# A change to a kernel

A Trainium2 kernel in raw Bass for eight cores. Each change is traced through the code before it is run; then its result is given, and at the end why.

## The inputs

From the reference program:

~~~python
D_MODEL = 2048
BATCH = 1
SEQ = 256
DEPTH = 1
CHUNK = 64
SSD_EXPAND = 2
SSD_D_INNER = SSD_EXPAND * D_MODEL
SSD_HEAD_DIM = 64
SSD_HEADS = SSD_D_INNER // SSD_HEAD_DIM
SSD_GROUPS = 8
SSD_HEADS_PER_GROUP = SSD_HEADS // SSD_GROUPS
SSD_STATE = 128
SSD_CONV = 4
SSD_CONV_DIM = SSD_D_INNER + 2 * SSD_GROUPS * SSD_STATE
SSD_NORM_GROUP = SSD_D_INNER // SSD_GROUPS
ATT_HEAD_DIM = 64
ATT_Q_HEADS = D_MODEL // ATT_HEAD_DIM
ATT_KV_HEADS = 8
ATT_GROUP = ATT_Q_HEADS // ATT_KV_HEADS
ATT_Q_WIDTH = ATT_Q_HEADS * ATT_HEAD_DIM
ATT_KV_WIDTH = ATT_KV_HEADS * ATT_HEAD_DIM
ATT_WINDOW = 128
WINDOW_CHUNKS = ATT_WINDOW // CHUNK
ATT_SCALE = ATT_HEAD_DIM ** -0.5
FFN_HIDDEN = -(-8 * D_MODEL // (3 * 256)) * 256
DEEPNORM_ALPHA = (2 * DEPTH) ** 0.25
DEEPNORM_BETA = (8 * DEPTH) ** -0.25
LN_EPS = 1e-5
RMS_EPS = 1e-5
IN_WIDTHS = (SSD_D_INNER, SSD_CONV_DIM, SSD_HEADS, ATT_Q_WIDTH, ATT_KV_WIDTH, ATT_KV_WIDTH, D_MODEL, D_MODEL)
N_IN = int(sum(IN_WIDTHS))
def setup_inputs(seed: int = 0) -> dict:
    key = jax.random.key(seed)
    ks = jax.random.split(key, 24)
    def nrm(k, shape, scale):
        return jax.random.normal(k, shape, F32) * scale
    x = jax.random.normal(ks[0], (BATCH, SEQ, D_MODEL), F32)
    w_in = nrm(ks[1], (DEPTH, D_MODEL, N_IN), D_MODEL ** -0.5)
    conv_w = nrm(ks[2], (DEPTH, SSD_CONV, SSD_CONV_DIM), SSD_CONV ** -0.5)
    conv_b = nrm(ks[3], (DEPTH, SSD_CONV_DIM), 0.02)
    dt0 = jnp.exp(jax.random.uniform(ks[4], (DEPTH, SSD_HEADS), F32, math.log(1e-3), math.log(1e-1)))
    dt_bias = dt0 + jnp.log(-jnp.expm1(-dt0))
    a_log = jnp.log(jax.random.uniform(ks[5], (DEPTH, SSD_HEADS), F32, 1.0, 16.0))
    d_skip = 1.0 + nrm(ks[6], (DEPTH, SSD_HEADS), 0.02)
    ssd_norm_w = 1.0 + nrm(ks[7], (DEPTH, SSD_D_INNER), 0.02)
    sinks = nrm(ks[8], (DEPTH, ATT_Q_HEADS), 1.0)
    w_pa = nrm(ks[9], (DEPTH, SSD_D_INNER, D_MODEL), SSD_D_INNER ** -0.5)
    w_pb = nrm(ks[10], (DEPTH, ATT_Q_WIDTH, D_MODEL), ATT_Q_WIDTH ** -0.5)
    w_o = nrm(ks[11], (DEPTH, D_MODEL, D_MODEL), DEEPNORM_BETA * D_MODEL ** -0.5)
    ln1_g = 1.0 + nrm(ks[12], (DEPTH, D_MODEL), 0.02)
    ln1_b = nrm(ks[13], (DEPTH, D_MODEL), 0.02)
    w_gu = nrm(ks[14], (DEPTH, D_MODEL, 2 * FFN_HIDDEN), D_MODEL ** -0.5)
    w_down = nrm(ks[15], (DEPTH, FFN_HIDDEN, D_MODEL), DEEPNORM_BETA * FFN_HIDDEN ** -0.5)
    ln2_g = 1.0 + nrm(ks[16], (DEPTH, D_MODEL), 0.02)
    ln2_b = nrm(ks[17], (DEPTH, D_MODEL), 0.02)
    return {"x": x, "w_in": w_in, "conv_w": conv_w, "conv_b": conv_b, "dt_bias": dt_bias,
            "a_log": a_log, "d_skip": d_skip, "ssd_norm_w": ssd_norm_w, "sinks": sinks,
            "w_pa": w_pa, "w_pb": w_pb, "w_o": w_o, "ln1_g": ln1_g, "ln1_b": ln1_b,
            "w_gu": w_gu, "w_down": w_down, "ln2_g": ln2_g, "ln2_b": ln2_b}
def setup_inputs(seed=0):
    import zlib
    import numpy as np
    out = dict(_drawn_inputs(seed))
    spreads = {}
    factors = {'conv_b': 7.481,
     'd_skip': 8.0,
     'ssd_norm_w': 8.0,
     'sinks': 56.905,
     'ln1_g': 2.783,
     'ln1_b': 2.667,
     'ln2_g': 8.444,
     'ln2_b': 8.216,
     'w_pb': 2.898}
    for name, (base, spread) in spreads.items():
        noise = np.random.default_rng([zlib.crc32(name.encode()), seed]).standard_normal(out[name].shape)
        drawn = base * np.exp(spread * noise) if base else spread * noise
        out[name] = __import__('jax').numpy.asarray(drawn.astype(out[name].dtype))
    for name, factor in factors.items():
        out[name] = (out[name] * factor).astype(out[name].dtype)
    return out
~~~

## The kernel

This version passes the check below. Parts that the changes do not touch are left out, as marked.

~~~python
from contextlib import ExitStack
import numpy as np
import concourse.bass as bass
from concourse import mybir
F32 = mybir.dt.float32
F32R = mybir.dt.float32r
ACT = mybir.ActivationFunctionType
ALU = mybir.AluOpType
AX = mybir.AxisListType
P = 128
CORES = 8
D_MODEL = 2048
SEQ = 256
OWN = SEQ // CORES
QUADS = P // OWN
QUAD_W = D_MODEL // QUADS
SSD_INNER = 2 * D_MODEL
SSD_HEADS = 64
SSD_GROUPS = 8
GROUP_HEADS = SSD_HEADS // SSD_GROUPS
SSD_STATE = 128
HEAD_DIM = 64
GROUP_W = SSD_INNER // SSD_GROUPS
CONV_TAPS = 4
CONV_DIM = SSD_INNER + 2 * SSD_GROUPS * SSD_STATE
Q_HEADS = 32
KV_HEADS = 8
KV_PAIRS = KV_HEADS // 2
ATT_CHUNK = 64
KEYS = 2 * ATT_CHUNK
KV_WIDTH = KV_HEADS * HEAD_DIM
FFN_HIDDEN = -(-8 * D_MODEL // (3 * 256)) * 256
HIDDEN_Q = FFN_HIDDEN // QUADS
HIDDEN_ROUNDS = [512, 512, HIDDEN_Q - 1024]
ALPHA = 2 ** 0.25
ATT_SCALE = HEAD_DIM ** -0.5
LN_EPS = 1e-5
RMS_EPS = 1e-5
Z_COL = 0
XS_COL = SSD_INNER
B_COL = XS_COL + SSD_INNER
C_COL = B_COL + SSD_GROUPS * SSD_STATE
DT_COL = Z_COL + SSD_INNER + CONV_DIM
Q_COL = DT_COL + SSD_HEADS
K_COL = Q_COL + Q_HEADS * HEAD_DIM
V_COL = K_COL + KV_WIDTH
GA_COL = V_COL + KV_WIDTH
GB_COL = GA_COL + D_MODEL
KT = D_MODEL // P
KT_H = FFN_HIDDEN // P
H_BLOCKS = HIDDEN_Q // P
CHUNK = 2048
RING = 10 * CHUNK
LOAD = 2 * CHUNK
LANDINGS = 12
TAIL = 15
IN_FLIGHT = 2 * LOAD
TURNS = 3
FEATS = 6
HALF = CHUNK // 2
DT_HALF = (KT // 2 + 1) * SSD_HEADS
REACH = CONV_TAPS - 1
FIRST_LIGHTS = 6
LIGHTS_PER_GROUP = 12
W_Q, W_Z0, W_Z1, W_GA, W_GB, W_PB, W_PA, W_O, W_GU, W_DOWN = 0, 1, 2, 3, 4, 5, 6, 7, 8, 14
WIDE_TILES = [KT] * 6 + [2 * KT, KT] + [KT] * 6 + [KT_H + 1]
K_PAST, K_WIN, K_QSUM, K_SEL, K_KEYS = 0, 128, 256, 384, 512
K_TRI, K_CAUSAL, K_DIAG, K_VALID = 640, 672, 736, 768
K_WIDTH = 770
F_CONV = 0
F_BIAS = F_CONV + SSD_GROUPS * FEATS * CONV_TAPS
F_NORM = F_BIAS + SSD_GROUPS * FEATS
F_WIDTH = F_NORM + 2 * KT
PACK = K_WIDTH + F_WIDTH + KT * (REACH + OWN)
R_DT, R_ALOG, R_SKIP = KV_HEADS, KV_HEADS + SSD_HEADS, KV_HEADS + 2 * SSD_HEADS
R_SMALL = KV_HEADS + 3 * SSD_HEADS
def schedule():
    steps, count = [], {"chunk": 0, "turn": 0}
    def add(kind, *details, chunk=False, turns=0):
        c = t = None
        if chunk:
            c = count["chunk"]
            count["chunk"] += 1
        if turns:
            t = count["turn"]
            count["turn"] += turns
        steps.append((kind, c, t, details))
    wide = [(w, k) for w, n in enumerate(WIDE_TILES) for k in range(n)]
    at = [0]
    def lights(n):
        for w, k in wide[at[0]:at[0] + n]:
            add("wide", w, k, chunk=True)
        at[0] += n
# ... lines 94 to 142 left out
            lights(upto - LIGHTS_PER_GROUP * f // FEATS)
    rest = W_PA * KT + KT - at[0]
    for f in range(3):
        for kind, details, turns in extra[SSD_GROUPS, f]:
            add(kind, *details, turns=turns)
        lights(rest // 3 if f < 2 else rest - 2 * (rest // 3))
    lights(KT)
    add("merge", turns=1)
    add("ln_params", turns=4)
    lights(KT)
    add("norm", 0, turns=2)
    add("x1_turn", turns=1)
    for r in range(len(HIDDEN_ROUNDS)):
        lights(2 * KT)
        add("h_turn", r, turns=1)
    lights(KT_H + 1)
    add("norm", 1, turns=2)
    assert at[0] == len(wide)
    return steps
def chunk_cols(kind, details):
    if kind == "dt":
        return 2 * DT_HALF
    if kind == "wide":
        w, k = details
        if W_GU <= w < W_DOWN:
            return QUADS * HIDDEN_ROUNDS[(w - W_GU) // 2]
        if w == W_DOWN and k >= KT_H - 1:
            return HALF
    return CHUNK
def load_plan(chunk_steps):
    cols = [chunk_cols(kind, details) for kind, c, t, details in chunk_steps]
    total = len(cols)
    lone = {total - 3, total - 2, total - 1}
    loads, held, chunk, at, begin = [], [], 0, 0, 0
    while chunk < total:
        ring, most = RING, LOAD
        end = chunk + 1
        while (chunk not in lone and end < total and end not in lone and sum(cols[chunk:end + 1]) <= most):
            end += 1
        width = sum(cols[chunk:end])
        if at + width > ring:
            at = 0
        free = max([last for lo, hi, last in held if lo < at + width and hi > at], default=0)
        loads.append((chunk, end, at, width, free, begin))
        held.append((at, at + width, end))
        begin += P * width
        at += width
        chunk = end
    places = []
    for n, (first, end, at, width, free, begin) in enumerate(loads):
        assert n < LANDINGS or free >= loads[n - LANDINGS][1]
        for c in range(first, end):
            places.append((n, at + sum(cols[first:c]), cols[c]))
    return loads, places
def hybrid_trunk(nc, a, out):
    steps = schedule()
    turn_of = {(kind,) + details: t for kind, c, t, details in steps if t is not None}
    chunk_steps = [s for s in steps if s[1] is not None]
    chunk_of = {(kind,) + details: c for kind, c, t, details in chunk_steps}
    loads, places = load_plan(chunk_steps)
    with ExitStack() as ctx:
        def sem(name):
            return ctx.enter_context(nc.semaphore(name))
        place = [(nc.sbuf_base + 63) // 64 * 64]
        def sbuf(name, *shape, dtype=F32, at=None):
            size = 4 * int(np.prod(shape))
            offset = place[0] if at is None else at[0]
            (place if at is None else at)[0] = offset + (size + 31) // 32 * 32
            assert offset + size <= nc.sbuf_usable_end, name
            return nc.alloc_sbuf_tensor_at(name + "_sb", [P, *shape], dtype, offset=offset)
# ... lines 213 to 222 left out
        cst, feat = pack[:, 0:K_WIDTH], pack[:, K_WIDTH:K_WIDTH + F_WIDTH]
# ... lines 224 to 226 left out
        after = sbuf("after", P)
        alpha_eye = sbuf("alpha_eye", P)
        rows = sbuf("rows", R_SMALL)
# ... lines 230 to 274 left out
        x1 = sbuf("x1", QUAD_W, at=mixer_only)
        x1_t = sbuf("x1_t", QUADS, P, at=mixer_only)
        gate_h = sbuf("gate_h", 512, at=mixer_only)
        hidden = sbuf("hidden", HIDDEN_Q, at=mixer_only)
        hidden_t = sbuf("hidden_t", H_BLOCKS, P, at=mixer_only)
        assert mixer_only[0] <= mixer_end
        quad_halves = sbuf("quad_halves", nc.vector.BN_STATS_DIM)
        quad_stat = sbuf("quad_stat", nc.vector.BN_AGGR_DIM)
        row_stat = sbuf("row_stat", 2)
        quad_dev = sbuf("quad_dev", 1)
        ln_rstd = sbuf("ln_rstd", 1)
        sqrt_warm = sbuf("sqrt_warm", 1)
        wide_ps = ctx.enter_context(nc.psum_tensor("wide_ps", [P, 2, 512], F32))
        tall_ps = ctx.enter_context(nc.psum_tensor("tall_ps", [P, 2, 512], F32))
        turn_ps = ctx.enter_context(nc.psum_tensor("turn_ps", [P, TURNS, 512], F32))
        y_ps = ctx.enter_context(nc.psum_tensor("y_ps", [P, 512], F32))[:]
        sinks = small[:, 0:KV_HEADS]
        dt_bias, a_log, d_skip = (small[:, o:o + SSD_HEADS] for o in (R_DT, R_ALOG, R_SKIP))
        rows_landed, consts_landed, params_landed = sem("rows_landed"), sem("consts_landed"), sem("params_landed")
# ... lines 294 to 298 left out
        chunk_used = sem("chunk_used")
        wide_taken = [sem(f"wide_taken{n}") for n in range(2)]
        kv_taken = sem("kv_taken")
        turn_done = sem("turn_done")
        turn_taken = [sem(f"turn_taken{n}") for n in range(TURNS)]
# ... lines 304 to 307 left out
        alog_exp, sp_arg, sp_exp, steps_ready = sem("alog_exp"), sem("sp_arg"), sem("sp_exp"), sem("steps_ready")
        own_terms_ready, seg_ready, decay_ready = sem("own_terms_ready"), sem("seg_ready"), sem("decay_ready")
        mix_ready, y_done, y_taken = sem("mix_ready"), sem("y_done"), sem("y_taken")
        y_var, y_sqrt, y_normed = sem("y_var"), sem("y_sqrt"), sem("y_normed")
        shifted, exp_done, prob_ready = sem("shifted"), sem("exp_done"), sem("prob_ready")
        merge_ready = sem("merge_ready")
        ln_quad, ln_dev, ln_sqrt = sem("ln_quad"), sem("ln_dev"), sem("ln_sqrt")
        warm_set = sem("warm_set")
        pool_step, consts_made = sem("pool_step"), sem("consts_made")
        ln_out = sem("ln_out")
        out_stored = sem("out_stored")
        dve_step = sem("dve_step")
        def wait_chunk(eng, c):
            eng.wait_ge(chunk_used, c + 1)
        def wait_landed(eng, n):
            eng.wait_ge(load_landed[n % LANDINGS], 16 * (n // LANDINGS + 1))
        def weights_of(c):
            n, at, width = places[c]
            return ring[:, at:at + width]
        def wait_wide(eng, w):
            wait_chunk(eng, chunk_of["wide", w, WIDE_TILES[w] - 1])
        def wait_turn(eng, t):
            eng.wait_ge(turn_done, t + 1)
        def wait_turn_taken(eng, t):
            eng.wait_ge(turn_taken[t % TURNS], t // TURNS + 1)
        def wait_wide_taken(eng, w):
            eng.wait_ge(wide_taken[w % 2], w // 2 + 1)
        def turn(t):
            return turn_ps[:, t % TURNS, :]
        def wide(w):
            return wide_ps[:, w % 2, :]
        split_chunks = [s for s in chunk_steps if s[0] in ("dt", "kv") or s[0] == "tall" and s[3][1] != 1]
        split_index = {(kind,) + details: n for n, (kind, c, t, details) in enumerate(split_chunks)}
        def half_columns(kind, m):
            n = DT_HALF if kind == "dt" else HALF
            return slice(n * m, n * (m + 1))
        def wait_half_free(eng, index, m):
            if index and m == 0:
                eng.wait_ge(half_used, index)
            elif index:
                wait_chunk(eng, split_chunks[index - 1][1])
        def hidden_round(r):
            return sum(HIDDEN_ROUNDS[:r]), HIDDEN_ROUNDS[r]
        block = ctx.enter_context(nc.Block())
        @block.sync
        def _(sp_eng):
            sp_eng.dma_start(rows[0:QUADS], a["rows"]).then_inc(rows_landed, 16)
            sp_eng.dma_start(pack[:], a["pack"]).then_inc(consts_landed, 16)
            params = places[chunk_of["wide", W_PA, 0]][0]
            for n, (first, end, at, width, free, begin) in enumerate(loads):
                if free:
                    sp_eng.wait_ge(chunk_used, free)
                if first >= len(places) - TAIL:
                    wait_landed(sp_eng, max(m for m in range(n - 1) if sum(loads[i][3] for i in range(m, n + 1)) > IN_FLIGHT))
                src = a["weights"][begin:begin + P * width].rearrange("(p c) -> p c", p=P)
                sp_eng.dma_start(ring[:, at:at + width], src).then_inc(load_landed[n % LANDINGS], 16)
                if n == 0:
                    sp_eng.dma_start(x_raw[:].rearrange("p n k t -> p (n k t)"), a["x_win"]).then_inc(x_landed, 16)
                if n == params:
                    sp_eng.dma_start(ln_rows[0:QUADS], a["ln_rows"]).then_inc(params_landed, 16)
            for n in range(2):
                cols = slice(QUAD_W // 2 * n, QUAD_W // 2 * (n + 1))
                sp_eng.wait_ge(ln_out, 2 + n)
                sp_eng.dma_start(out[:, cols], res[:, cols]).then_inc(out_stored, 16)
            sp_eng.wait_ge(out_stored, 32)
        @block.gpsimd
        def _(pool):
            nc.gpsimd.memset(ones[:], 1.0).then_inc(pool_step, 1)
            nc.gpsimd.memset(alpha_eye[:], ALPHA).then_inc(pool_step, 1)
            nc.gpsimd.memset(kz[:], 0.0).then_inc(kz_zeroed, 1)
            nc.gpsimd.memset(sqrt_warm[:], 1.0).then_inc(warm_set, 1)
            pool.wait_ge(pool_step, 2)
            nc.gpsimd.affine_select(ident[:], ones[:], [[-1, P]], ALU.is_equal, 0.0, base=0, channel_multiplier=1
                                    ).then_inc(consts_made, 1)
            nc.gpsimd.affine_select(after[:], ones[:], [[-1, P]], ALU.is_gt, 0.0, base=0, channel_multiplier=1
                                    ).then_inc(consts_made, 1)
            nc.gpsimd.affine_select(alpha_eye[:], alpha_eye[:], [[-1, P]], ALU.is_equal, 0.0, base=0, channel_multiplier=1
                                    ).then_inc(consts_made, 1)
        @block.tensor
        def _(pe):
            def begin_turn(t):
                if t >= TURNS:
                    wait_turn_taken(pe, t - TURNS)
            def chunk_here(c):
                wait_landed(pe, places[c][0])
                return weights_of(c)
            def turn_tiles(t, tiles):
                begin_turn(t)
                for n, tile in enumerate(tiles):
                    mm = pe.transpose(turn(t)[:, P * n:P * n + P], tile, ident[:])
                mm.then_inc(turn_done, 1)
            def stationary(w, k):
                if w < W_PB:
                    return x_own[:, k, REACH:REACH + OWN]
                if w == W_PB:
                    src, n = yatt_t, k
                elif w == W_PA:
                    return y_t[:, k // KT, k % KT, :]
                else:
                    src, n = (merged_t if w == W_O else x1_t if w < W_DOWN else hidden_t), k
                return src[:, n // QUADS, OWN * (n % QUADS):OWN * (n % QUADS) + OWN]
            def wide_chunk(c, w, k):
                last = k == WIDE_TILES[w] - 1
                if k == 0 and w >= 2:
                    wait_wide_taken(pe, w - 2)
                if w == W_PB and k == 0:
                    for u in range(2):
                        wait_turn_taken(pe, turn_of["attend", u])
                if w == W_PA and k % KT == 0:
                    wait_turn_taken(pe, turn_of["y_turn", k // KT])
                if w == W_O and k == 0:
                    wait_turn_taken(pe, turn_of["merge",])
                if w == W_GU and k == 0:
                    wait_turn_taken(pe, turn_of["x1_turn",])
                if w == W_DOWN and k == 0:
                    for r in range(len(HIDDEN_ROUNDS)):
                        wait_turn_taken(pe, turn_of["h_turn", r])
                residual = w in (W_O, W_DOWN)
                if k == 0 and w == W_O:
                    for j in range(QUADS):
                        for b in range(QUADS):
                            pe.matmul(wide(w)[OWN * j:OWN * j + OWN, P * b:P * b + P], x_own[:, QUADS * j + b, REACH:REACH + OWN],
                                      alpha_eye[:], start=b == 0, stop=False, skip_group_check=True)
                elif k == 0 and w == W_DOWN:
                    for j in range(QUADS):
                        pe.matmul(wide(w)[OWN * j:OWN * j + OWN, :], alpha_eye[:, OWN * j:OWN * (j + 1)], x1[:],
                                  start=True, stop=False)
                n = HIDDEN_ROUNDS[(w - W_GU) // 2] if W_GU <= w < W_DOWN else QUAD_W
                first = 0
                if w == W_DOWN and k >= KT_H - 1:
                    n = QUAD_W // 2
                    first, k = n * (k - KT_H + 1), KT_H - 1
                weights = chunk_here(c)
                for j in range(QUADS):
                    mm = pe.matmul(wide(w)[OWN * j:OWN * j + OWN, first:first + n], stationary(w, k), weights[:, n * j:n * j + n],
                                   start=k == 0 and not residual, stop=last, skip_group_check=w == W_O)
                mm.then_inc(chunk_used, 1)
            def split_half(m, *chunk):
                done = 2 * split_index[chunk] + m + 1
                pe.wait_ge(hi_done, done)
                pe.wait_ge(lo_done, done)
                return w_hi[:, m, :], w_lo[:, m, :]
            def split_products(bank, step, *chunk):
                for m in range(2):
# ... lines 452 to 459 left out
                    if m == 0:
                        mm.then_inc(half_used, 1)
                mm.then_inc(chunk_used, 1)
            def tall_chunk(c, g, f):
                n = FEATS * g + f
                if n < 2:
                    pe.wait_ge(kv_taken, n + 1)
                else:
                    pe.wait_ge(proj_taken, n - 1)
                bank = tall_ps[:, n % 2, :]
                if f == 1:
                    weights = chunk_here(c)
                    for k in range(KT):
                        mm = pe.matmul(bank[:, 0:3 * (REACH + OWN)], weights[:, P * k:P * k + P],
                                       x_own[:, k:k + 1, :].to_broadcast([P, 3, REACH + OWN]),
                                       start=k == 0, stop=k == KT - 1)
                    mm.then_inc(chunk_used, 1)
                    return
                split_products(bank, P, "tall", g, f)
            pe.wait_ge(rows_landed, 16)
            pe.wait_ge(consts_landed, 16)
            for kind, c, t, details in steps:
# ... lines 482 to 501 left out
                elif kind == "kv":
                    for m in range(2):
# ... lines 504 to 511 left out
                        if m == 0:
                            mm.then_inc(half_used, 1)
                    mm.then_inc(chunk_used, 1)
                elif kind == "decay_sums":
                    pe.wait_ge(steps_ready, 1)
# ... lines 517 to 519 left out
                    pe.matmul(turn(t)[:, SSD_HEADS:2 * SSD_HEADS], cst[:, K_WIN:K_WIN + P], nda[:, 1, :], start=True, stop=True
                              ).then_inc(turn_done, 1)
                elif kind == "k_turn":
                    pe.wait_ge(kv_taken, 1)
                    turn_tiles(t, [k_tm[:, P * n:P * n + P] for n in range(KV_PAIRS)])
                elif kind == "tall":
                    tall_chunk(c, *details)
                elif kind == "wide":
                    wide_chunk(c, *details)
                elif kind == "decay":
                    pe.wait_ge(own_terms_ready, details[0] + 1)
                    begin_turn(t)
                    pe.matmul(turn(t)[:, 0:GROUP_HEADS * OWN], ones[:], own_terms[:].rearrange("p h l -> p (h l)"),
                              start=True, stop=True).then_inc(turn_done, 1)
                elif kind == "scores_cb":
                    g = details[0]
                    pe.wait_ge(conv_act, FEATS * g + 2)
                    begin_turn(t)
                    for m in range(2):
                        mm = pe.matmul(turn(t)[:, OWN * m:OWN * m + OWN], b_act[:, g % 2, P * m:P * m + P], c_act[:, g % 2, :],
                                       start=True, stop=True)
                    mm.then_inc(turn_done, 1)
                elif kind == "x_turn":
                    g, f = details
# ... lines 544 to 565 left out
                elif kind == "scores":
# ... lines 567 to 570 left out
                    for n in range(4):
                        pair, odd = divmod(4 * u + n, 2)
                        mm = pe.matmul(turn(t)[:, KEYS * n:KEYS * n + KEYS], q_t[:, pair, :], kz[:, odd, pair, :],
                                       start=True, stop=True)
                    mm.then_inc(turn_done, 1)
                elif kind == "p_turn":
                    u = details[0]
                    pe.wait_ge(prob_ready, u + 1)
                    turn_tiles(t, [prob[:, 4 * u + n, :] for n in range(4)])
                elif kind == "attend":
                    u = details[0]
                    wait_turn_taken(pe, turn_of["p_turn", u])
                    begin_turn(t)
                    for n in range(4):
                        pair = (4 * u + n) // 2
                        mm = pe.matmul(turn(t)[:, P * n:P * n + P], v_tm[:, P * pair:P * pair + P], prob_t[:, 4 * u + n, :],
                                       start=True, stop=True)
                    mm.then_inc(turn_done, 1)
                elif kind == "merge":
                    pe.wait_ge(merge_ready, 1)
                    turn_tiles(t, [merged[:, P * n:P * n + P] for n in range(QUADS)])
                elif kind == "norm":
                    n = details[0]
                    for u, (ready, stat) in enumerate(((ln_quad, quad_stat), (ln_dev, quad_dev))):
                        pe.wait_ge(ready, n + 1)
                        begin_turn(t + u)
                        pe.matmul(turn(t + u)[:, 0:2 - u], cst[:, K_QSUM:K_QSUM + P], stat[:], start=True, stop=True
                                  ).then_inc(turn_done, 1)
                elif kind == "x1_turn":
                    pe.wait_ge(ln_out, 1)
                    turn_tiles(t, [x1[:, P * n:P * n + P] for n in range(QUADS)])
                elif kind == "h_turn":
                    lo, size = hidden_round(details[0])
                    wait_wide_taken(pe, W_GU + 2 * details[0] + 1)
                    turn_tiles(t, [hidden[:, lo + P * n:lo + P * n + P] for n in range(size // P)])
        @block.scalar
        def _(act):
            A = nc.scalar.activation
            for kind, c, t, details in steps:
                if kind == "small":
                    wait_turn(act, t)
                    A(small[:], turn(t)[:, 0:R_SMALL], ACT.Copy).then_inc(turn_taken[t % TURNS], 1)
                    wait_turn_taken(act, t)
                    A(exp_alog[:], a_log, ACT.Exp).then_inc(alog_exp, 1)
                elif kind == "x_split":
# ... lines 616 to 618 left out
                elif kind in ("dt_split", "kv_split", "tall_split"):
                    chunk = (kind.removesuffix("_split"),) + details
                    weights, index = weights_of(chunk_of[chunk]), split_index[chunk]
                    wait_landed(act, places[chunk_of[chunk]][0])
                    if index == 0:
                        act.wait_ge(x_lo_done, 2)
# ... lines 625 to 683 left out
                elif kind == "p_turn":
                    u = details[0]
                    wait_turn(act, t)
                    A(prob_t[:, 4 * u:4 * u + 4, :].rearrange("p a t -> p (a t)"), turn(t), ACT.Copy
                      ).then_inc(turn_taken[t % TURNS], 1)
                elif kind == "attend":
                    u = details[0]
# ... lines 691 to 693 left out
                    A(yatt_t[HEAD_DIM:P, 2 * u:2 * u + 2, :], o[HEAD_DIM:P, 1], ACT.Copy
                      ).then_inc(turn_taken[t % TURNS], 1)
                elif kind in ("merge", "x1_turn"):
                    wait_turn(act, t)
                    dst = merged_t if kind == "merge" else x1_t
                    A(dst[:].rearrange("p a t -> p (a t)"), turn(t), ACT.Copy).then_inc(turn_taken[t % TURNS], 1)
                elif kind == "norm":
                    if details[0] == 0:
                        act.wait_ge(warm_set, 1)
                    A(sqrt_warm[:], sqrt_warm[:], ACT.Sqrt)
                    wait_turn_taken(act, t + 1)
                    A(ln_rstd[:], ln_rstd[:], ACT.Sqrt).then_inc(ln_sqrt, 1)
                elif kind == "h_turn":
                    lo, size = hidden_round(details[0])
                    wait_turn(act, t)
                    A(hidden_t[:, lo // P:(lo + size) // P, :].rearrange("p a t -> p (a t)"), turn(t)[:, 0:size], ACT.Copy
                      ).then_inc(turn_taken[t % TURNS], 1)
                elif kind == "wide" and details[1] == WIDE_TILES[details[0]] - 1:
                    w = details[0]
                    if w == W_Q:
                        wait_wide(act, w)
                        A(q_sb[:], wide(w), ACT.Copy, scale=ATT_SCALE).then_inc(wide_taken[w % 2], 1)
                    elif w in (W_Z0, W_Z1):
                        wait_wide(act, w)
                        A(z_act[:, w - W_Z0, :], wide(w), ACT.Silu).then_inc(wide_taken[w % 2], 1)
                    elif w in (W_GA, W_GB):
                        wait_wide(act, w)
                        A((gate_a if w == W_GA else gate_b)[:], wide(w), ACT.Sigmoid).then_inc(wide_taken[w % 2], 1)
                    elif W_GU <= w < W_DOWN and (w - W_GU) % 2 == 0:
                        wait_wide(act, w)
# ... lines 724 to 728 left out
        def _(dve):
            V = nc.vector
            stepped = [0]
            def link(ins):
                ins.then_inc(dve_step, 1)
                stepped[0] += 1
                dve.wait_ge(dve_step, stepped[0])
            def heads(v, g):
                return v[:, :, GROUP_HEADS * g:GROUP_HEADS * g + GROUP_HEADS].unsqueeze(3).to_broadcast([P, 2, GROUP_HEADS, OWN])
# ... lines 738 to 794 left out
            def shift_scores(u, t):
                half = slice(4 * u, 4 * u + 4)
                wait_turn(dve, t)
                keys = cst[:, K_KEYS:K_KEYS + KEYS].unsqueeze(1).to_broadcast([P, 4, KEYS])
                V.tensor_tensor(prob[:, half, :], turn(t).rearrange("p (a s) -> p a s", a=4), keys, ALU.add
                                ).then_inc(turn_taken[t % TURNS], 1)
                wait_turn_taken(dve, t)
                link(V.tensor_reduce(peak[:, half], prob[:, half, :], AX.X, ALU.max))
                link(V.tensor_tensor(peak[:, half], peak[:, half], sinks[:, half], ALU.max))
                link(V.tensor_tensor(sink_d[:, half], sinks[:, half], peak[:, half], ALU.subtract))
                V.tensor_tensor(prob[:, half, :], prob[:, half, :], peak[:, half].unsqueeze(2).to_broadcast([P, 4, KEYS]), ALU.subtract
                                ).then_inc(shifted, 1)
            def normalize(u):
                half = slice(4 * u, 4 * u + 4)
                dve.wait_ge(exp_done, u + 1)
                link(V.tensor_reduce(denom[:, half], prob[:, half, :], AX.X, ALU.add))
                link(V.tensor_tensor(denom[:, half], denom[:, half], sink_d[:, half], ALU.add))
                link(V.reciprocal(denom[:, half], denom[:, half]))
                V.tensor_tensor(prob[:, half, :], prob[:, half, :], denom[:, half].unsqueeze(2).to_broadcast([P, 4, KEYS]), ALU.mult
                                ).then_inc(prob_ready, 1)
            def layer_norm(n, t):
                w = W_O if n == 0 else W_DOWN
                wait_wide(dve, w)
                wait_turn_taken(dve, turn_of["ln_params",] + 3)
                link(V.bn_stats(quad_halves[:], wide(w)))
                V.bn_aggr(quad_stat[:], quad_halves[:]).then_inc(ln_quad, 1)
                wait_turn(dve, t)
                V.tensor_copy(row_stat[:], turn(t)[:, 0:2]).then_inc(turn_taken[t % TURNS], 1)
                wait_turn_taken(dve, t)
                link(V.tensor_tensor(quad_dev[:], quad_stat[:, 0:1], row_stat[:, 0:1], ALU.subtract))
                V.tensor_tensor(quad_dev[:], quad_dev[:], quad_dev[:], ALU.mult).then_inc(ln_dev, 1)
                V.scalar_tensor_tensor(res[:], wide(w), row_stat[:, 0:1], ln_par[:, 2 * n, :], ALU.subtract, ALU.mult
                                       ).then_inc(wide_taken[w % 2], 1)
                wait_wide_taken(dve, w)
                wait_turn(dve, t + 1)
                V.scalar_tensor_tensor(ln_rstd[:], turn(t + 1)[:, 0:1], LN_EPS, row_stat[:, 1:2], ALU.add, ALU.add
                                       ).then_inc(turn_taken[(t + 1) % TURNS], 1)
                dve.wait_ge(ln_sqrt, n + 1)
                link(V.reciprocal(ln_rstd[:], ln_rstd[:]))
                dst, parts = (x1, 1) if n == 0 else (res, 2)
                for h in range(parts):
                    cols = slice(QUAD_W // parts * h, QUAD_W // parts * (h + 1))
                    V.scalar_tensor_tensor(dst[:, cols], res[:, cols], ln_rstd[:], ln_par[:, 2 * n + 1, cols], ALU.mult, ALU.add
                                           ).then_inc(ln_out, 1)
            dve.wait_ge(consts_landed, 16)
            for kind, c, t, details in steps:
                if kind == "dt_sum":
# ... lines 842 to 941 left out
                elif kind == "wide" and details[1] == WIDE_TILES[details[0]] - 1:
# ... lines 943 to 947 left out
                    elif w == W_PA:
                        wait_wide(dve, w)
                        wait_wide_taken(dve, W_GA)
                        wait_wide_taken(dve, W_PB)
                        V.tensor_tensor(merged[:], gate_a[:], wide(w), ALU.mult).then_inc(wide_taken[w % 2], 1)
                        wait_wide_taken(dve, w)
                        V.tensor_tensor(merged[:], merged[:], gate_b[:], ALU.add).then_inc(merge_ready, 1)
# ... lines 955 to 960 left out
def constants(core):
    s, l = np.arange(P)[:, None], np.arange(P)[None, :]
    own = np.arange(OWN)[None, :]
    cst = np.zeros((P, K_WIDTH), np.float32)
    first = (core * OWN // ATT_CHUNK + 1) * ATT_CHUNK - SEQ
    own0 = core * OWN - first - P
    cst[:, K_PAST:K_PAST + P] = np.where(s < own0, 1.0, 0.0) + 0 * l
    cst[:, K_WIN:K_WIN + P] = np.where(l < own0, (s > l) & (s < own0), -1.0 * ((s >= own0) & (s <= l)))
    cst[:, K_QSUM:K_QSUM + P] = np.where(s % OWN == l % OWN, 1.0 / QUADS, 0.0)
    cst[:QUADS, K_SEL:K_SEL + P] = s[:QUADS] == l // OWN
    cst[:, K_KEYS:K_KEYS + KEYS] = np.where(np.arange(KEYS) + first + SEQ - KEYS >= 0, 0.0, -1e30)
    cst[:, K_TRI:K_TRI + OWN] = (s >= own0) & (s - own0 <= own)
    cst[:, K_CAUSAL:K_CAUSAL + OWN] = 1.0
    cst[:, K_CAUSAL + OWN:K_CAUSAL + 2 * OWN] = s - own0 <= own
    cst[:, K_DIAG:K_DIAG + OWN] = s - own0 == own
# ... lines 976 to 978 left out
def kernel(**inputs):
# ... lines 980 to 983 left out
    def row_tiles(w):
        return w.reshape(-1, P, w.shape[1])
    def quad_rows(w, blocks):
        return w.reshape(QUADS, blocks, P, -1).transpose(1, 0, 2, 3).reshape(QUADS * blocks, P, -1)
    def tall(g):
        starts = [B_COL + P * g, C_COL + P * g] + [XS_COL + GROUP_W * g + P * f for f in range(4)]
        return np.stack([row_tiles(w_in[:, o:o + P]).transpose(1, 0, 2).reshape(P, -1) for o in starts])
# ... lines 991 to 996 left out
    def gu_round(lo, size):
        return np.stack([quad_rows(gu[:, up, :, lo:lo + size].reshape(D_MODEL, -1), QUADS) for up in range(2)])
# ... lines 999 to 1005 left out
    w_down = quad_rows(v["w_down"], H_BLOCKS)
    w_dt = row_tiles(w_in[:, DT_COL:Q_COL]).transpose(1, 0, 2).reshape(P, -1)
    parts = {
# ... lines 1009 to 1011 left out
        "w_wide": np.stack([row_tiles(w) for w in wides]),
        "w_pb": w_pb,
        "w_pa": np.concatenate([quad_rows(v["w_pa"][n * D_MODEL:(n + 1) * D_MODEL], 4) for n in range(2)]),
        "w_o": quad_rows(v["w_o"], QUADS),
        "w_gu": np.stack([gu_round(512 * r, 512) for r in range(2)]),
        "w_gu_last": gu_round(1024, HIDDEN_ROUNDS[2]),
        "w_down": w_down[:-1],
        "w_down_last": w_down[-1].reshape(P, QUADS, 2, -1).transpose(2, 0, 1, 3).reshape(2, P, -1),
    }
    def chunk_weights(kind, details):
        if kind == "dt":
            return parts["w_dt"]
        if kind == "kv":
            return parts["w_kv"][details[0]]
        if kind == "tall":
            return parts["w_tall"][details[0], details[1]]
        w, k = details
        if w < W_PB:
            return parts["w_wide"][w, k]
        if w == W_PB:
            return parts["w_pb"][k]
        if w == W_PA:
            return parts["w_pa"][k]
        if w == W_O:
            return parts["w_o"][k]
        if w == W_DOWN:
            return parts["w_down"][k] if k < KT_H - 1 else parts["w_down_last"][k - KT_H + 1]
        r, up = divmod(w - W_GU, 2)
        return parts["w_gu"][r, up, k] if r < 2 else parts["w_gu_last"][up, k]
    chunk_steps = [s for s in schedule() if s[1] is not None]
    weights = []
    for first, end, *rest in load_plan(chunk_steps)[0]:
        block = [chunk_weights(kind, details) for kind, c, t, details in chunk_steps[first:end]]
        weights.append(np.concatenate(block, axis=1).reshape(-1))
# ... lines 1046 to 1053 left out
    def columns(tokens):
        return np.ascontiguousarray(tokens.T.reshape(KT, P, -1).transpose(1, 0, 2))
    maps = []
    for core in range(CORES):
# ... lines 1058 to 1066 left out
    args = {n: nc.dram_tensor(n, w.shape, mybir.dt.from_np(w.dtype), kind="ExternalInput").ap() for n, w in maps[0].items()}
    out = nc.dram_tensor("out", (P, QUAD_W), F32, kind="ExternalOutput").ap()
    hybrid_trunk(nc, args, out)
    got = run_bass_kernel_spmd(nc, maps, core_ids=list(range(CORES)))
    rows = [r["out"].reshape(QUADS, OWN, QUAD_W).transpose(1, 0, 2).reshape(OWN, D_MODEL) for r in got.results]
    return np.concatenate(rows)[None]
~~~

## The check

Each version is built for the chip and then run in the instruction-level simulator with its race detector on. The run must end, and the outputs must be finite and agree with the reference within bounds. A version can fail by a data race, a semaphore race, a deadlock, NaN or inf, wrong values, a read of memory that it has not written, or a refusal by the build. The simulator fills memory that was never written with NaN and refuses most reads of bytes that still belong to an earlier tile.

## Change 1, to the kernel above

~~~diff
--- before.py
+++ after.py
@@ -53,6 +53,7 @@
 RING = 10 * CHUNK
 LOAD = 2 * CHUNK
 LANDINGS = 12
+TUPLES = 6
 TAIL = 15
 IN_FLIGHT = 2 * LOAD
 TURNS = 3
@@ -63,10 +64,11 @@
 FIRST_LIGHTS = 6
 LIGHTS_PER_GROUP = 12
 W_Q, W_Z0, W_Z1, W_GA, W_GB, W_PB, W_PA, W_O, W_GU, W_DOWN = 0, 1, 2, 3, 4, 5, 6, 7, 8, 14
-WIDE_TILES = [KT] * 6 + [2 * KT, KT] + [KT] * 6 + [KT_H + 1]
-K_PAST, K_WIN, K_QSUM, K_SEL, K_KEYS = 0, 128, 256, 384, 512
-K_TRI, K_CAUSAL, K_DIAG, K_VALID = 640, 672, 736, 768
-K_WIDTH = 770
+LAST_COLS = [256, 128, 128]
+WIDE_TILES = [KT] * 6 + [2 * KT, KT] + [KT] * 6 + [KT_H + len(LAST_COLS) - 1]
+K_PAST, K_WIN, K_SAME, K_SEL, K_KEYS = 0, 128, 256, 384, 512
+K_TRI, K_CAUSAL, K_DIAG, K_VALID, K_QUAD = 640, 672, 736, 768, 770
+K_WIDTH = 774
 F_CONV = 0
 F_BIAS = F_CONV + SSD_GROUPS * FEATS * CONV_TAPS
 F_NORM = F_BIAS + SSD_GROUPS * FEATS
@@ -146,17 +148,23 @@
         for kind, details, turns in extra[SSD_GROUPS, f]:
             add(kind, *details, turns=turns)
         lights(rest // 3 if f < 2 else rest - 2 * (rest // 3))
+    lights(KT // 2)
+    add("ln_params", turns=4)
+    lights(KT // 4)
+    add("residual", W_O)
+    lights(KT // 4)
+    add("merge", turns=1)
     lights(KT)
-    add("merge", turns=1)
-    add("ln_params", turns=4)
-    lights(KT)
-    add("norm", 0, turns=2)
+    add("norm", 0, turns=1)
     add("x1_turn", turns=1)
     for r in range(len(HIDDEN_ROUNDS)):
-        lights(2 * KT)
+        lights(KT + KT // 2)
+        if r == len(HIDDEN_ROUNDS) - 1:
+            add("residual", W_DOWN)
+        lights(KT // 2)
         add("h_turn", r, turns=1)
-    lights(KT_H + 1)
-    add("norm", 1, turns=2)
+    lights(WIDE_TILES[W_DOWN])
+    add("norm", 1, turns=1)
     assert at[0] == len(wide)
     return steps
 def chunk_cols(kind, details):
@@ -167,12 +175,12 @@
         if W_GU <= w < W_DOWN:
             return QUADS * HIDDEN_ROUNDS[(w - W_GU) // 2]
         if w == W_DOWN and k >= KT_H - 1:
-            return HALF
+            return QUADS * LAST_COLS[k - KT_H + 1]
     return CHUNK
 def load_plan(chunk_steps):
     cols = [chunk_cols(kind, details) for kind, c, t, details in chunk_steps]
     total = len(cols)
-    lone = {total - 3, total - 2, total - 1}
+    lone = set(range(total - len(LAST_COLS) - 1, total))
     loads, held, chunk, at, begin = [], [], 0, 0, 0
     while chunk < total:
         ring, most = RING, LOAD
@@ -278,10 +286,10 @@
         hidden = sbuf("hidden", HIDDEN_Q, at=mixer_only)
         hidden_t = sbuf("hidden_t", H_BLOCKS, P, at=mixer_only)
         assert mixer_only[0] <= mixer_end
-        quad_halves = sbuf("quad_halves", nc.vector.BN_STATS_DIM)
-        quad_stat = sbuf("quad_stat", nc.vector.BN_AGGR_DIM)
+        quad_tuples = sbuf("quad_tuples", len(LAST_COLS), TUPLES)
+        quad_spread = sbuf("quad_spread", QUADS * len(LAST_COLS) * TUPLES)
         row_stat = sbuf("row_stat", 2)
-        quad_dev = sbuf("quad_dev", 1)
+        ln_eps = sbuf("ln_eps", 1)
         ln_rstd = sbuf("ln_rstd", 1)
         sqrt_warm = sbuf("sqrt_warm", 1)
         wide_ps = ctx.enter_context(nc.psum_tensor("wide_ps", [P, 2, 512], F32))
@@ -311,7 +319,7 @@
         y_var, y_sqrt, y_normed = sem("y_var"), sem("y_sqrt"), sem("y_normed")
         shifted, exp_done, prob_ready = sem("shifted"), sem("exp_done"), sem("prob_ready")
         merge_ready = sem("merge_ready")
-        ln_quad, ln_dev, ln_sqrt = sem("ln_quad"), sem("ln_dev"), sem("ln_sqrt")
+        ln_quad, ln_sqrt = sem("ln_quad"), sem("ln_sqrt")
         warm_set = sem("warm_set")
         pool_step, consts_made = sem("pool_step"), sem("consts_made")
         ln_out = sem("ln_out")
@@ -346,19 +354,18 @@
                 eng.wait_ge(half_used, index)
             elif index:
                 wait_chunk(eng, split_chunks[index - 1][1])
+        def norm_pieces(n):
+            return len(LAST_COLS) if n else 1
         def hidden_round(r):
             return sum(HIDDEN_ROUNDS[:r]), HIDDEN_ROUNDS[r]
         block = ctx.enter_context(nc.Block())
         @block.sync
         def _(sp_eng):
-            sp_eng.dma_start(rows[0:QUADS], a["rows"]).then_inc(rows_landed, 16)
             sp_eng.dma_start(pack[:], a["pack"]).then_inc(consts_landed, 16)
             params = places[chunk_of["wide", W_PA, 0]][0]
             for n, (first, end, at, width, free, begin) in enumerate(loads):
                 if free:
                     sp_eng.wait_ge(chunk_used, free)
-                if first >= len(places) - TAIL:
-                    wait_landed(sp_eng, max(m for m in range(n - 1) if sum(loads[i][3] for i in range(m, n + 1)) > IN_FLIGHT))
                 src = a["weights"][begin:begin + P * width].rearrange("(p c) -> p c", p=P)
                 sp_eng.dma_start(ring[:, at:at + width], src).then_inc(load_landed[n % LANDINGS], 16)
                 if n == 0:
@@ -375,7 +382,8 @@
             nc.gpsimd.memset(ones[:], 1.0).then_inc(pool_step, 1)
             nc.gpsimd.memset(alpha_eye[:], ALPHA).then_inc(pool_step, 1)
             nc.gpsimd.memset(kz[:], 0.0).then_inc(kz_zeroed, 1)
-            nc.gpsimd.memset(sqrt_warm[:], 1.0).then_inc(warm_set, 1)
+            nc.gpsimd.memset(sqrt_warm[:], 1.0)
+            nc.gpsimd.memset(ln_eps[:], LN_EPS).then_inc(warm_set, 1)
             pool.wait_ge(pool_step, 2)
             nc.gpsimd.affine_select(ident[:], ones[:], [[-1, P]], ALU.is_equal, 0.0, base=0, channel_multiplier=1
                                     ).then_inc(consts_made, 1)
@@ -407,8 +415,8 @@
                     src, n = (merged_t if w == W_O else x1_t if w < W_DOWN else hidden_t), k
                 return src[:, n // QUADS, OWN * (n % QUADS):OWN * (n % QUADS) + OWN]
             def wide_chunk(c, w, k):
-                last = k == WIDE_TILES[w] - 1
-                if k == 0 and w >= 2:
+                last = k == WIDE_TILES[w] - 1 or w == W_DOWN and k >= KT_H - 1
+                if k == 0 and w >= 2 and w not in (W_O, W_DOWN):
                     wait_wide_taken(pe, w - 2)
                 if w == W_PB and k == 0:
                     for u in range(2):
@@ -422,26 +430,28 @@
                 if w == W_DOWN and k == 0:
                     for r in range(len(HIDDEN_ROUNDS)):
                         wait_turn_taken(pe, turn_of["h_turn", r])
-                residual = w in (W_O, W_DOWN)
-                if k == 0 and w == W_O:
+                begun = w in (W_O, W_DOWN)
+                n = HIDDEN_ROUNDS[(w - W_GU) // 2] if W_GU <= w < W_DOWN else QUAD_W
+                first = 0
+                if w == W_DOWN and k >= KT_H - 1:
+                    piece = k - KT_H + 1
+                    first, n, k = sum(LAST_COLS[:piece]), LAST_COLS[piece], KT_H - 1
+                weights = chunk_here(c)
+                for j in range(QUADS):
+                    mm = pe.matmul(wide(w)[OWN * j:OWN * j + OWN, first:first + n], stationary(w, k), weights[:, n * j:n * j + n],
+                                   start=k == 0 and not begun, stop=last, skip_group_check=begun)
+                mm.then_inc(chunk_used, 1)
+            def residual(w):
+                wait_wide_taken(pe, w - 2)
+                if w == W_O:
                     for j in range(QUADS):
                         for b in range(QUADS):
                             pe.matmul(wide(w)[OWN * j:OWN * j + OWN, P * b:P * b + P], x_own[:, QUADS * j + b, REACH:REACH + OWN],
                                       alpha_eye[:], start=b == 0, stop=False, skip_group_check=True)
-                elif k == 0 and w == W_DOWN:
+                else:
                     for j in range(QUADS):
                         pe.matmul(wide(w)[OWN * j:OWN * j + OWN, :], alpha_eye[:, OWN * j:OWN * (j + 1)], x1[:],
-                                  start=True, stop=False)
-                n = HIDDEN_ROUNDS[(w - W_GU) // 2] if W_GU <= w < W_DOWN else QUAD_W
-                first = 0
-                if w == W_DOWN and k >= KT_H - 1:
-                    n = QUAD_W // 2
-                    first, k = n * (k - KT_H + 1), KT_H - 1
-                weights = chunk_here(c)
-                for j in range(QUADS):
-                    mm = pe.matmul(wide(w)[OWN * j:OWN * j + OWN, first:first + n], stationary(w, k), weights[:, n * j:n * j + n],
-                                   start=k == 0 and not residual, stop=last, skip_group_check=w == W_O)
-                mm.then_inc(chunk_used, 1)
+                                  start=True, stop=False, skip_group_check=True)
             def split_half(m, *chunk):
                 done = 2 * split_index[chunk] + m + 1
                 pe.wait_ge(hi_done, done)
@@ -526,6 +536,8 @@
                     tall_chunk(c, *details)
                 elif kind == "wide":
                     wide_chunk(c, *details)
+                elif kind == "residual":
+                    residual(*details)
                 elif kind == "decay":
                     pe.wait_ge(own_terms_ready, details[0] + 1)
                     begin_turn(t)
@@ -591,11 +603,11 @@
                     turn_tiles(t, [merged[:, P * n:P * n + P] for n in range(QUADS)])
                 elif kind == "norm":
                     n = details[0]
-                    for u, (ready, stat) in enumerate(((ln_quad, quad_stat), (ln_dev, quad_dev))):
-                        pe.wait_ge(ready, n + 1)
-                        begin_turn(t + u)
-                        pe.matmul(turn(t + u)[:, 0:2 - u], cst[:, K_QSUM:K_QSUM + P], stat[:], start=True, stop=True
-                                  ).then_inc(turn_done, 1)
+                    size = QUADS * TUPLES * norm_pieces(n)
+                    pe.wait_ge(ln_quad, n + 1)
+                    begin_turn(t)
+                    pe.matmul(turn(t)[:, 0:size], cst[:, K_SAME:K_SAME + P], quad_spread[:, 0:size], start=True, stop=True
+                              ).then_inc(turn_done, 1)
                 elif kind == "x1_turn":
                     pe.wait_ge(ln_out, 1)
                     turn_tiles(t, [x1[:, P * n:P * n + P] for n in range(QUADS)])
@@ -606,6 +618,7 @@
         @block.scalar
         def _(act):
             A = nc.scalar.activation
+            act.dma_start(rows[0:QUADS], a["rows"]).then_inc(rows_landed, 16)
             for kind, c, t, details in steps:
                 if kind == "small":
                     wait_turn(act, t)
@@ -701,8 +714,8 @@
                     if details[0] == 0:
                         act.wait_ge(warm_set, 1)
                     A(sqrt_warm[:], sqrt_warm[:], ACT.Sqrt)
-                    wait_turn_taken(act, t + 1)
-                    A(ln_rstd[:], ln_rstd[:], ACT.Sqrt).then_inc(ln_sqrt, 1)
+                    wait_turn_taken(act, t)
+                    A(ln_rstd[:], row_stat[:, 1:2], ACT.Sqrt, bias=ln_eps[:]).then_inc(ln_sqrt, 1)
                 elif kind == "h_turn":
                     lo, size = hidden_round(details[0])
                     wait_turn(act, t)
@@ -814,21 +827,27 @@
                                 ).then_inc(prob_ready, 1)
             def layer_norm(n, t):
                 w = W_O if n == 0 else W_DOWN
-                wait_wide(dve, w)
+                pieces = norm_pieces(n)
+                cols = [QUAD_W] if n == 0 else LAST_COLS
                 wait_turn_taken(dve, turn_of["ln_params",] + 3)
-                link(V.bn_stats(quad_halves[:], wide(w)))
-                V.bn_aggr(quad_stat[:], quad_halves[:]).then_inc(ln_quad, 1)
+                dve.wait_ge(consts_landed, 16)
+                for piece in range(pieces):
+                    wait_chunk(dve, chunk_of["wide", w, WIDE_TILES[w] - pieces + piece])
+                    first = sum(cols[:piece])
+                    stats = V.bn_stats(quad_tuples[:, piece, :], wide(w)[:, first:first + cols[piece]])
+                    if piece == pieces - 1:
+                        link(stats)
+                shape = [P, QUADS, TUPLES * pieces]
+                tuples = quad_tuples[:, 0:pieces, :].rearrange("p a s -> p (a s)").unsqueeze(1).to_broadcast(shape)
+                quad = cst[:, K_QUAD:K_QUAD + QUADS].unsqueeze(2).to_broadcast(shape)
+                V.tensor_tensor(quad_spread[:, 0:QUADS * TUPLES * pieces].rearrange("p (q s) -> p q s", q=QUADS), tuples, quad, ALU.mult
+                                ).then_inc(ln_quad, 1)
                 wait_turn(dve, t)
-                V.tensor_copy(row_stat[:], turn(t)[:, 0:2]).then_inc(turn_taken[t % TURNS], 1)
+                V.bn_aggr(row_stat[:], turn(t)[:, 0:QUADS * TUPLES * pieces]).then_inc(turn_taken[t % TURNS], 1)
                 wait_turn_taken(dve, t)
-                link(V.tensor_tensor(quad_dev[:], quad_stat[:, 0:1], row_stat[:, 0:1], ALU.subtract))
-                V.tensor_tensor(quad_dev[:], quad_dev[:], quad_dev[:], ALU.mult).then_inc(ln_dev, 1)
                 V.scalar_tensor_tensor(res[:], wide(w), row_stat[:, 0:1], ln_par[:, 2 * n, :], ALU.subtract, ALU.mult
                                        ).then_inc(wide_taken[w % 2], 1)
                 wait_wide_taken(dve, w)
-                wait_turn(dve, t + 1)
-                V.scalar_tensor_tensor(ln_rstd[:], turn(t + 1)[:, 0:1], LN_EPS, row_stat[:, 1:2], ALU.add, ALU.add
-                                       ).then_inc(turn_taken[(t + 1) % TURNS], 1)
                 dve.wait_ge(ln_sqrt, n + 1)
                 link(V.reciprocal(ln_rstd[:], ln_rstd[:]))
                 dst, parts = (x1, 1) if n == 0 else (res, 2)
@@ -966,7 +985,8 @@
     own0 = core * OWN - first - P
     cst[:, K_PAST:K_PAST + P] = np.where(s < own0, 1.0, 0.0) + 0 * l
     cst[:, K_WIN:K_WIN + P] = np.where(l < own0, (s > l) & (s < own0), -1.0 * ((s >= own0) & (s <= l)))
-    cst[:, K_QSUM:K_QSUM + P] = np.where(s % OWN == l % OWN, 1.0 / QUADS, 0.0)
+    cst[:, K_SAME:K_SAME + P] = s % OWN == l % OWN
+    cst[:, K_QUAD:K_QUAD + QUADS] = s // OWN == l[:, :QUADS]
     cst[:QUADS, K_SEL:K_SEL + P] = s[:QUADS] == l // OWN
     cst[:, K_KEYS:K_KEYS + KEYS] = np.where(np.arange(KEYS) + first + SEQ - KEYS >= 0, 0.0, -1e30)
     cst[:, K_TRI:K_TRI + OWN] = (s >= own0) & (s - own0 <= own)
@@ -1015,8 +1035,6 @@
         "w_o": quad_rows(v["w_o"], QUADS),
         "w_gu": np.stack([gu_round(512 * r, 512) for r in range(2)]),
         "w_gu_last": gu_round(1024, HIDDEN_ROUNDS[2]),
-        "w_down": w_down[:-1],
-        "w_down_last": w_down[-1].reshape(P, QUADS, 2, -1).transpose(2, 0, 1, 3).reshape(2, P, -1),
     }
     def chunk_weights(kind, details):
         if kind == "dt":
@@ -1035,7 +1053,9 @@
         if w == W_O:
             return parts["w_o"][k]
         if w == W_DOWN:
-            return parts["w_down"][k] if k < KT_H - 1 else parts["w_down_last"][k - KT_H + 1]
+            piece = max(k - KT_H + 1, 0)
+            cols = slice(sum(LAST_COLS[:piece]), sum(LAST_COLS[:piece + 1])) if k >= KT_H - 1 else slice(None)
+            return w_down[k - piece].reshape(P, QUADS, -1)[:, :, cols].reshape(P, -1)
         r, up = divmod(w - W_GU, 2)
         return parts["w_gu"][r, up, k] if r < 2 else parts["w_gu_last"][up, k]
     chunk_steps = [s for s in schedule() if s[1] is not None]
~~~

### Trace

**Step 1. Diff inventory.**
- Constants: `TUPLES = 6`, `LAST_COLS = [256, 128, 128]`. `WIDE_TILES[W_DOWN]` becomes 46. K_SAME replaces K_QSUM, K_QUAD sits at 770, K_WIDTH is 774.
- `schedule`: `ln_params` moves before `merge`, `residual` steps are added, and `norm` takes one turn.
- `chunk_cols` and `load_plan`: last widths are 1024, 512, 512, and four chunks are lone.
- SBUF: `quad_tuples`, `quad_spread` and `ln_eps` are added; three small tiles go. `ln_dev` goes.
- Sync: the rows DMA moves to the scalar queue, and the in-flight wait near the tail is removed.
- Pool: `sqrt_warm` loses its increment, and the `ln_eps` memset carries `warm_set`.
- PE: `residual(w)` is split out of `wide_chunk`, there are three last pieces, and there is one norm matmul.
- ACT: Sqrt reads `row_stat[:, 1:2]` with bias `ln_eps`.
- DVE: `layer_norm` runs `bn_stats` per piece, spreads, and runs `bn_aggr` on PSUM.
- Host: K_SAME and K_QUAD columns, and slices of `w_down`.

**Step 2. Constants and host layout.** FFN_HIDDEN = 5632, KT_H = 44, rounds 512, 512, 384. K_VALID occupies 768 and 769 and K_QUAD 770 to 773, so nothing overlaps. `s // OWN == l[:, :QUADS]` is (128, 4). For k = 43, 44, 45 the host takes `piece` 0, 1, 2 and `w_down[43]` with columns 0:256, 256:384, 384:512. Widths are 1024, 512, 512. PE uses `weights[:, n * j:n * j + n]` with n = 256, 128, 128. These agree. The constants body is partly left out.

**Step 3. Loads without the removed wait.** Can load n reuse a landing semaphore too soon? The surviving lines are `if free: sp_eng.wait_ge(chunk_used, free)` and `assert n < LANDINGS or free >= loads[n - LANDINGS][1]`. The last twelve loads contain the lone 2048, 1024, 512, 512, one more load of 2048 and seven loads of 4096, over 34000 columns against a ring of 20480. The previous occupant of the bytes is therefore later than load n-12. The removed `wait_landed` limited traffic only; ring reuse is still closed by `free`.

**Step 4. Rows DMA and memsets.** `act.dma_start(rows[0:QUADS], ...)` increments `rows_landed` by 16, and PE waits for 16. For the memsets: does `warm_set` at 1 cover `sqrt_warm`? Each Q7 core finishes its share of one Pool instruction before the next, and an instruction completes only after all eight cores, as the Trainium skill's GPSIMD engine page states. Completion of the `ln_eps` memset therefore follows every core's share of `sqrt_warm`. ACT waits for `warm_set` before both reads.

**Step 5. Residual for W_O.** `wide(7)` is bank 1. At the residual PE is at k = 28 of W_PA, in bank 0. `wait_wide_taken(pe, 5)` asks `wide_taken[1] >= 3`, from w = 1, 3, 5. W_PB ended many steps earlier, so its reader is not behind this step. `start=b == 0` clears one bank and quadrant; b = 1 to 3 find clear bits and overwrite. W_O then uses `start=False` and accumulates. The four remaining W_PA chunks touch only bank 0.

**Step 6. Residual for W_DOWN.** `wide(14)` is bank 0. The residual comes after w = 12 completes and 8 chunks of w = 13, in bank 1. `wait_wide_taken(pe, 12)` asks `wide_taken[0] >= 7`, and the seven are w = 0, 2, ..., 12. ACT reads w = 12 before this step in order. x1 was awaited by PE through `ln_out` at `x1_turn`. There is no cycle here.

**Step 7. Turns.** `ln_params` uses four turns before `merge`. `begin_turn` for its fourth waits for its first to be taken. Its readers are in lines left out, and where `ln_par` lies cannot be judged. Norm now uses one turn: PE increments `turn_done`, DVE `bn_aggr` increments `turn_taken`, and ACT waits `wait_turn_taken(act, t)`. Then `ln_sqrt` releases DVE. The chain is acyclic.

**Step 8. Statistics arithmetic.** n = 0: one tuple row of 6, spread to 4 × 6 = 24 columns. n = 1: 3 × 6 = 18, spread to 72, exactly `quad_spread`. K_SAME sums partitions with equal s % 32, and K_QUAD leaves one nonzero quadrant per column block, so every row receives all four quads' tuples. `bn_aggr` gets one PSUM input and writes two values. With counts carried in the tuples, unequal pieces weigh correctly; the Trainium skill does not say how the instruction weighs them. ACT forms sqrt(var + eps), then DVE inverts it, which matches the former formula.

**Step 9. DVE ordering inside the tuples.** Only the last `bn_stats` is linked. DVE is strict FIFO and all three write separate tuples; the reader waits for the last one's completion. WAR of `row_stat` between norms is closed by `dve.wait_ge(ln_sqrt, n + 1)` in norm 0 for ACT's read, and by `wait_wide_taken(dve, w)` for DVE's own.

**Step 10. PSUM at the last pieces.** The old code had `wait_wide(dve, w)` ahead of `bn_stats`, so DVE read the bank only after the final matmul. The new line is `wait_chunk(dve, chunk_of["wide", w, WIDE_TILES[w] - pieces + piece])`. For n = 1:
- piece 0: DVE waits for chunk k = 43, then reads `wide(14)[:, 0:256]`, bank 0, all 128 partitions.
- meanwhile PE issues chunk k = 44: `pe.matmul(wide(w)[OWN * j:OWN * j + OWN, 256:384], ...)`, bank 0, quadrants 0 to 3.

Does anything order the two? PE at k = 44 has only `chunk_here(c)`, a wait on the load landing. The `wait_turn_taken` lines apply at k = 0. DVE does not wait for k = 44 before reading piece 0. Piece 1's read at 256:384 is likewise unordered with k = 45 writing 384:512.

The bytes are disjoint, but the Trainium skill's PSUM page says a TensorE write and a VectorE read on one bank and quadrant collide even at disjoint columns, and that guarding must be by bank × quadrant. Nothing closes this. Norm 0 has one piece and waits for its last chunk, so it is clean.

**Step 11. Would the two meet in time?** The chunks have separate loads, so k = 44 may already have landed when k = 43 ends; its four fp32 matmuls then follow at once while DVE streams 256 elements. With a late landing the read could finish first, but no wait enforces that. A detector that compares bytes alone would see no overlap, and this is the main uncertainty.

**Step 12. Weighing.** Waits, counts, layouts and arithmetic hold in the printed lines. The one open fault is the PE write into bank 0 beside the DVE `bn_stats` read of the same bank in the second layer norm. It follows directly from the narrowed wait, and no semaphore orders it. The forecast is a PSUM bank conflict, reported as a data race; a pass remains possible if only byte overlap is tested.

Verdict before the run: it fails with a data race (chance of passing: 38 in 100).

### Result

The version failed with a data race.

~~~text
PsumBankConflict: PSUM bank conflict (core 0): PE WRITE(wide_ps) and the earlier DVE READ(wide_ps) both use PSUM bank 0, partitions 0-31, and nothing orders them: the earlier instruction is DVE instruction #472 and engine PE is only synchronized with DVE instructions through #471.
Prior Instruction I-5950 : DVE BNStats wait:S[chunk_used]>=341 out=[dt.float32@quad_tuples_sb_110_set:[[18, 128], [1, 6]]] in=[dt.float32@wide_ps_set:[[1024, 128], [1, 256]]] 
Current Instruction I-4203 :  PE Matmult wait:S[load_landed4]>=240 out=[dt.float32@wide_ps_set+256:[[1024, 32], [1, 128]]] in=[dt.float32@ring_sb_49_set+13312:[[20480, 128], [1, 128]], dt.float32@hidden_t_sb_109_set+1376:[[1408, 128], [1, 32]]] start_tensor_calc=False stop_tensor_calc=True tile_size=(128, 32) tile_position=(0, 0) 
~~~

## Trying a fix

Step 10 found it. DVE instruction #472 is piece 0's `bn_stats`, released at `chunk_used` 341; the PE Matmult at `wide_ps` offset 256 is piece 1, also in bank 0. The narrowed `wait_chunk` must cover every later piece sharing the bank, hence the last chunk.

~~~diff
--- before.py
+++ after.py
@@ -832,6 +832,6 @@
                 wait_turn_taken(dve, turn_of["ln_params",] + 3)
                 dve.wait_ge(consts_landed, 16)
+                wait_wide(dve, w)
                 for piece in range(pieces):
-                    wait_chunk(dve, chunk_of["wide", w, WIDE_TILES[w] - pieces + piece])
                     first = sum(cols[:piece])
                     stats = V.bn_stats(quad_tuples[:, piece, :], wide(w)[:, first:first + cols[piece]])
~~~

`wait_wide(dve, w)` waits for the final chunk, so all PE writes of bank 0 precede all three `bn_stats` reads. PE needs nothing from this norm before that chunk, so no cycle arises. The three small loads, unequal tuples and single norm matmul stay. Remaining risk lies in code the stopped run never reached: the 72-column `bn_aggr`, its weighting of unequal pieces, and the output values. The first norm already ran the same path with one piece. Chance of passing: 88 in 100.

The patched version passed the check.

The run confirms that waiting for the last chunk before the first `bn_stats` cures the conflict; the patched version was not run on a chip. It also shows the 72-column `bn_aggr` and the unequal tuples agreeing within the check's bounds. Given up is reading early pieces while later ones are computed; the split loads and the three `bn_stats` stay. Norm 0 already waited for its last chunk, so it needed no repair.

## Why change 1 failed

The rule that decides the case is to guard PSUM by bank and quadrant, because disjoint columns still collide; the Trainium skill's PSUM page gives it. Before the change, `wait_wide(dve, w)` put every write to the bank ahead of the first read.

A chip could be harmed whenever the two overlap: the PSUM page gives `PSUM_COLLISION`, status 1004, and mostly wrong data for the reader. Overlap depends on when the load lands (not run).

The trace in hindsight. Step 10 decided it, and also named the like pair, piece 1's read against k = 45, which the message does not name. The result settles step 11's doubt: the detector compares PSUM banks and partitions, not bytes alone.

Step 7 leaves the readers of the `ln_params` turns open, because their lines are left out. Step 8's weighing of unequal tuples rested on an assumption that the failure did not test; the patched version keeps pieces of 256, 128 and 128 columns and passes, so it holds within the check's bounds.

To carry over. When a wait for a finished PSUM bank is split into waits for column pieces, check that no later matmul writes that bank and quadrant during each early read; disjoint columns do not separate them.
